# A change to a kernel

A Trainium2 kernel in Tile. Each change is traced through the code before it is run; then its result is given, and at the end why.

## The inputs

From the reference program:

~~~python
D_MODEL = 1024
BATCH = 1
SEQ = 512
DEPTH = 1
CHUNK = 64
Q_BLOCK = 128
N_META = 16
SB_HEADS = 8
SB_HEAD_DIM = 64
GLA_HEADS = 4
GLA_HEAD_DK = 128
GLA_HEAD_DV = 256
GATE_RANK = 16
GATE_TAU = 16.0
D_FF = 2816
CONV_W = 3
N_BRANCHES = 2
EPS = 1e-6
SB_WIDTH = SB_HEADS * SB_HEAD_DIM
GLA_K_WIDTH = GLA_HEADS * GLA_HEAD_DK
GLA_V_WIDTH = GLA_HEADS * GLA_HEAD_DV
IN_WIDTHS = (SB_WIDTH, SB_WIDTH, SB_WIDTH, GLA_K_WIDTH, GLA_K_WIDTH, GLA_V_WIDTH, GLA_V_WIDTH, GATE_RANK, N_BRANCHES * D_MODEL)
IN_TOTAL = 3 * SB_WIDTH + 2 * GLA_K_WIDTH + 2 * GLA_V_WIDTH + GATE_RANK + N_BRANCHES * D_MODEL
kernel_name = "hybrid_stickbreak_gla_convffn_block"
_drawn_inputs = setup_inputs
def setup_inputs(seed: int = 0) -> dict:
    key = jax.random.key(seed)
    ks = jax.random.split(key, 20)
    f32 = jnp.float32
    def nrm(k, shape, scale):
        return jax.random.normal(k, shape, f32) * scale
    def gain(k, n):
        return 1.0 + 0.02 * jax.random.normal(k, (DEPTH, n), f32)
    return {
        "x": nrm(ks[0], (BATCH, SEQ, D_MODEL), 1.0),
        "meta_tokens": nrm(ks[1], (N_META, D_MODEL), 1.0),
        "norm_mix_pre": gain(ks[2], D_MODEL),
        "w_in": nrm(ks[3], (DEPTH, D_MODEL, IN_TOTAL), D_MODEL ** -0.5),
        "w_gk_up": nrm(ks[4], (DEPTH, GATE_RANK, GLA_K_WIDTH), GATE_RANK ** -0.5),
        "b_gk": nrm(ks[5], (DEPTH, GLA_K_WIDTH), 0.1),
        "gla_head_norm": gain(ks[6], GLA_HEAD_DV),
        "w_sb_out": nrm(ks[7], (DEPTH, SB_WIDTH, D_MODEL), SB_WIDTH ** -0.5),
        "w_gla_out": nrm(ks[8], (DEPTH, GLA_V_WIDTH, D_MODEL), GLA_V_WIDTH ** -0.5),
        "w_o": nrm(ks[9], (DEPTH, D_MODEL, D_MODEL), D_MODEL ** -0.5),
        "norm_mix_post": gain(ks[10], D_MODEL),
        "norm_ffn_pre": gain(ks[11], D_MODEL),
        "w_ffn_up": nrm(ks[12], (DEPTH, D_MODEL, D_FF), D_MODEL ** -0.5),
        "w_ffn_gate": nrm(ks[13], (DEPTH, D_MODEL, D_FF), D_MODEL ** -0.5),
        "conv_w": nrm(ks[14], (DEPTH, CONV_W, D_FF), CONV_W ** -0.5),
        "conv_b": nrm(ks[15], (DEPTH, D_FF), 0.02),
        "w_ffn_down": nrm(ks[16], (DEPTH, D_FF, D_MODEL), D_FF ** -0.5),
        "norm_ffn_post": gain(ks[17], D_MODEL),
    }
def setup_inputs(seed=0):
    import zlib
    import numpy as np
    out = dict(_drawn_inputs(seed))
    spreads = {}
    factors = {'gla_head_norm': 4.892,
     'norm_mix_post': 3.547,
     'norm_ffn_pre': 3.407,
     'conv_b': 4.79,
     'norm_ffn_post': 4.973}
    for name, (base, spread) in spreads.items():
        noise = np.random.default_rng([zlib.crc32(name.encode()), seed]).standard_normal(out[name].shape)
        drawn = base * np.exp(spread * noise) if base else spread * noise
        out[name] = __import__('jax').numpy.asarray(drawn.astype(out[name].dtype))
    for name, factor in factors.items():
        out[name] = (out[name] * factor).astype(out[name].dtype)
    return out
~~~

## The kernel

This version passes the check below. Parts that the changes do not touch are left out, as marked.

~~~python
import math
from contextlib import ExitStack
import concourse.bass as bass
import concourse.tile as tile
from concourse import mybir
from concourse.masks import make_identity
from concourse._compat import with_exitstack
F32 = mybir.dt.float32
F32R = mybir.dt.float32r
I32 = mybir.dt.int32
AF = mybir.ActivationFunctionType
ALU = mybir.AluOpType
PSUM = bass.MemoryType.PSUM
P = 128
D = 1024
KT = D // P
NM = 16
SEQ = 512
T = NM + SEQ
SPLIT = 272
T0 = 14
TQ = T - T0
ALL = ((0, SPLIT), (SPLIT, T))
LATE = ((T0, SPLIT), (SPLIT, T))
OUTS = ((0, SPLIT - T0), (SPLIT - T0, TQ))
FFNS = ((0, 256), (256, TQ))
SBH, SBD = 8, 64
GH, GK, GV = 4, 128, 256
RANK = 16
FF = 2816
FT = FF // P
EPS = 1e-6
SET_LN_EXP = 6
C_SBQ, C_SBK, C_SBV = 0, 512, 1024
C_GQ, C_GK, C_GV, C_GR, C_LR = 1536, 2048, 2560, 3584, 4608
C_MSB, C_MGLA = 4624, 5648
WIDTHS = (KT, GV // P, KT, KT, (NM - T0) * KT, 4 * FT)
CHUNKS = [(0, 128), (128, 128), (256, 128), (384, 128), (512, 16)]
WARM = 6
GA = 3
CUT = (8, 16)
EARLY = 3
WIDE, LEVELS = (64, 32), (16, 8, 4, 2, 1)
@with_exitstack
def block_kernel(ctx: ExitStack, tc: tile.TileContext, by_feature, x, meta_tokens, norm_mix_pre, w_in, w_gk_up, b_gk,
                 gla_head_norm, w_sb_out, w_gla_out, w_o, norm_mix_post, norm_ffn_pre, w_ffn_up,
                 w_ffn_gate, conv_w, conv_b, w_ffn_down, norm_ffn_post, out):
    nc = tc.nc
    pe, act, dve, pool, sp = nc.tensor, nc.scalar, nc.vector, nc.gpsimd, nc.sync
    x = x[0]
    out = out[0]
    w_in, w_gk_up, w_sb_out, w_gla_out, w_o = w_in[0], w_gk_up[0], w_sb_out[0], w_gla_out[0], w_o[0]
    w_up, w_gate, w_down = w_ffn_up[0], w_ffn_gate[0], w_ffn_down[0]
    conv_w = conv_w[0]
    psm = ctx.enter_context(tc.tile_pool(name="psm", bufs=2, space=PSUM))
    pss = ctx.enter_context(tc.tile_pool(name="pss", bufs=2, space=PSUM))
    cst = ctx.enter_context(tc.tile_pool(name="cst", bufs=1))
    wp = ctx.enter_context(tc.tile_pool(name="wp", bufs=3))
    def mmt(name):
        return psm.tile([P, 1024], F32, tag="mm", name=name)
    def pst(name, tag="s"):
        return pss.tile([P, 512], F32, tag=tag, name=name)
    def f32(ap):
        return ap.bitcast(F32)
    last_raw = [None]
    def load_w(src, nk, name, hi_out=None, lo_out=None, lo_eng=pool, into=None):
        ncol = src.shape[-1]
        raw = wp.tile([P, nk, ncol], F32, tag="raw", name=f"raw_{name}")
        sp.dma_start(raw, src)
        last_raw[0] = raw
        if hi_out is None:
            hi_out = (into or wp).tile([P, nk, ncol], F32R, tag="wh", name=f"wh_{name}", bufs=2)
            lo_out = (into or wp).tile([P, nk, ncol], F32R, tag="wl", name=f"wl_{name}", bufs=2)
        act.copy(hi_out, raw)
        lo_eng.tensor_tensor(out=lo_out, in0=raw, in1=f32(hi_out), op=ALU.subtract)
        return hi_out, lo_out
    def cols(w, c0, n=P):
        return w[:, c0 : c0 + n].rearrange("(k p) m -> p k m", p=P)
    def wrows(w, k0, nk, c0, c1):
        return w[k0 * P : (k0 + nk) * P, c0:c1].rearrange("(k p) m -> p k m", p=P)
    def proj(w, xh, xl, segs, name, apart=False):
        wh, wl = w
        nk, m = wh.shape[1], wh.shape[2]
        (l0, l1), (_, l2) = segs
        pt = mmt(f"pt_{name}")
        segs = [(pt[:m, 512 - l1 + l0 : 512], l0, l1), (pt[:m, 512 : 512 + l2 - l1], l1, l2)]
        steps = [(k, a, b) for k in range(nk) for a, b in ((wh, xh), (wh, xl), (wl, xh))]
        for grp in ([[s] for s in segs] if apart else [segs]):
            for n, (k, a, b) in enumerate(steps):
                for dst, lo, hi in grp:
                    pe.matmul(dst, a[:, k, :], b[:, k, lo:hi], start=n == 0, stop=n == len(steps) - 1)
        return pt[:m, 512 - l1 + l0 : 512 + l2 - l1]
    last_exp = [None]
    def rstd_of(pl, ss, n, name, between=None):
        shp = list(ss.shape)
        r0 = pl.tile(shp, F32, tag=f"rs_r{shp[1]}", name=f"r0_{name}")
        act.activation(r0, ss, AF.Ln, scale=1.0 / n, bias=epst[: shp[0]])
        last_exp[0] = act.activation(r0, r0, AF.Exp, scale=-0.5)
        v = pl.tile(shp, F32, tag=f"rs_v{shp[1]}", name=f"v_{name}")
        dve.tensor_scalar(out=v, in0=ss, scalar1=-0.5 / n, scalar2=-0.5 * EPS, op0=ALU.mult, op1=ALU.add)
        if between:
            between()
        a = pl.tile(shp, F32, tag=f"rs_a{shp[1]}", name=f"a_{name}")
        if shp[1] == 1:
            dve.tensor_scalar(out=a, in0=v, scalar1=r0, scalar2=r0, op0=ALU.mult, op1=ALU.mult)
        else:
            dve.tensor_tensor(out=a, in0=r0, in1=r0, op=ALU.mult)
            dve.tensor_tensor(out=a, in0=a, in1=v, op=ALU.mult)
        dve.scalar_tensor_tensor(out=a, in0=a, scalar=1.5, in1=r0, op0=ALU.add, op1=ALU.mult)
        return a
    last_low = [None]
    def split(hi, lo, src):
        act.copy(hi, src)
        last_low[0] = dve.tensor_tensor(out=lo, in0=src, in1=f32(hi), op=ALU.subtract)
    def split_v(hi, lo, src):
        dve.tensor_copy(hi, src)
        dve.tensor_tensor(out=lo, in0=src, in1=f32(hi), op=ALU.subtract)
    def tables(n):
        return act.add_instruction(mybir.InstLoadActFuncSet(
            act_func_set_id=n, name=nc.get_next_instruction_name(), engine=mybir.EngineType.Activation, ins=[], outs=[]))
    def sigmoid(pl, x, m, nm, bufs=1, tag="lse", out=None):
        e = pl.tile(list(x.shape), F32, tag=tag, name=f"lse{nm}", bufs=bufs)
        act.activation(e, x, AF.Abs)
        if m is not None:
            dve.tensor_scalar(out=m, in0=x, scalar1=0.0, scalar2=None, op0=ALU.min)
        act.activation(e, e, AF.Exp, scale=-1.0)
        act.activation(e, e, AF.Ln, bias=1.0)
        if m is not None:
            dve.tensor_tensor(out=e, in0=m, in1=e, op=ALU.subtract)
        else:
            dve.scalar_tensor_tensor(out=e, in0=x, scalar=0.0, in1=e, op0=ALU.min, op1=ALU.subtract)
        out = e if out is None else out
        act.activation(out, e, AF.Exp)
        return out
    epst = cst.tile([P, 1], F32, name="epst")
    dve.memset(epst, EPS)
    tables(SET_LN_EXP)
    ident = cst.tile([P, P], F32, name="ident")
    make_identity(nc, ident)
    tri = cst.tile([P, P], F32R, name="tri")
    neg1 = cst.tile([P, P], F32R, name="neg1")
    ucum = cst.tile([P, P], F32, name="ucum")
    bf = cst.tile([P, sum(WIDTHS)], F32, name="bf")
    gT, ghT, g1T, g2T, mT, cw = (bf[:, sum(WIDTHS[:i]) : sum(WIDTHS[: i + 1])] for i in range(len(WIDTHS)))
    mT = mT.rearrange("p (t k) -> p t k", k=KT)
    cw = cw.rearrange("p (r m) -> p r m", m=FT)
    p1 = ExitStack()
    ph = p1.enter_context(tc.tile_pool(name="ph", bufs=1))
    hnh = ph.tile([P, KT, T], F32R, name="hnh")
    hnl = ph.tile([P, KT, T], F32R, name="hnl")
    last_yg = [None]
    last_hi = [None]
    def split_g(pl, hi, lo, src, g, nm, lo_eng=dve):
        y = pl.tile([P, *src.shape[1:]], F32, tag="yg", name=f"yg{nm}", bufs=4)
        last_yg[0] = dve.tensor_tensor(out=y, in0=src, in1=g.unsqueeze(2).broadcast_to(list(src.shape)), op=ALU.mult)
        last_hi[0] = act.copy(hi, y)
        return lo_eng.tensor_tensor(out=lo, in0=y, in1=f32(hi), op=ALU.subtract)
    def diagonal(pl, r, n, nm):
        d = pl.tile([P, P], F32, tag="dr", name=f"dr{nm}", bufs=2)
        dve.tensor_scalar(out=d[:n, :n], in0=ident[:n, :n], scalar1=r, scalar2=None, op0=ALU.mult)
        return d[:n, :n]
    with tc.tile_pool(name="p0", bufs=2, side="right") as p0:
        xts = {i: p0.tile([P, D], F32, name=f"xt{i}", bufs=1) for i in range(1, 5)}
        gbc = p0.tile([P, D], F32, name="gbc", bufs=1)
        xm = p0.tile([P, P], F32, name="xm", bufs=1)
        sp.dma_start(xts[1], x[0:P, :])
        sp.dma_start(gbc, norm_mix_pre[0].partition_broadcast(P))
        sp.dma_start(xts[2], x[P : 2 * P, :])
        sp.dma_start(xm, meta_tokens.rearrange("t (k p) -> (t k) p", p=P))
        sp.dma_start(bf, by_feature)
        def warm(n, nm):
            tp = pst(f"warm{nm}", "z")
            for _ in range(n):
                pe.matmul(tp[:, :P], ident, ident, start=True, stop=True)
        warm(10, 0)
        same = p0.tile([P, P], F32, name="same", bufs=1)
        pool.memset(same, 1.0)
        sv = same.rearrange("p (t k) -> p t k", k=KT)
        pool.affine_select(out=sv, in_=sv, compare_op=ALU.is_ge, fill=0.0, base=0, pattern=[[-KT, NM], [0, KT]], channel_multiplier=1)
        sel = pool.affine_select(out=sv, in_=sv, compare_op=ALU.is_ge, fill=0.0, base=KT - 1, pattern=[[KT, NM], [0, KT]], channel_multiplier=-1)
        def stats(i, after=None):
            xt = xts.get(i, xm)
            junk = p0.tile([P, D], F32, tag="junk", name=f"junk{i}", bufs=1)
            ss = p0.tile([P, 1], F32, tag="ss", name=f"ss{i}")
            with tc.issue_after(after.ins) if after else ExitStack():
                act.activation(junk[:, : xt.shape[1]], xt, AF.Square, accum_out=ss)
            if not i:
                tp = pst("ssm")
                pe.matmul(tp[:, :1], same, ss, start=True, stop=True)
                ss = tp[:, :1]
            return diagonal(p0, rstd_of(p0, ss, D, f"in{i}"), P, f"in{i}")
        def turned(i, dr):
            if not i:
                tp = pst("tpm")
                last_tp[0] = pe.matmul(tp[:, :P], xm, dr, start=True, stop=True)
                split_g(p0, hnh[:, :, :NM], hnl[:, :, :NM], tp[:, :P].rearrange("p (t k) -> p k t", k=KT), gT, "m")
                return
            t = slice(NM + (i - 1) * P, NM + i * P)
            for b in range(2):
                tp = pst(f"tp{i}_{b}", "sz"[i % 2])
                for k in range(4):
                    c = (4 * b + k) * P
                    last_tp[0] = pe.matmul(tp[:, k * P : (k + 1) * P], xgs[i][:, c : c + P], dr, start=True, stop=True)
                ks = slice(4 * b, 4 * b + 4)
                tp = tp.rearrange("p (k t) -> p k t", k=4)
                last_hi[0] = act.copy(hnh[:, ks, t], tp)
                last_yg[0] = dve.tensor_tensor(out=hnl[:, ks, t], in0=tp, in1=f32(hnh[:, ks, t]), op=ALU.subtract)
        xgs = {}
        def gained_x(i):
            xgs[i] = p0.tile([P, D], F32, tag="xg", name=f"xg{i}")
            return dve.tensor_tensor(out=xgs[i], in0=xts[i], in1=gbc, op=ALU.mult)
        last_tp = [None]
        gained_x(1)
        d1 = stats(1)
        gained_x(2)
        d2 = stats(2, last_exp[0])
        turned(1, d1)
        d0 = stats(0, last_exp[0])
        turned(2, d2)
        with tc.issue_after(last_exp[0].ins):
            first = {"k": load_w(cols(w_in, C_GK), KT, "gk0", lo_eng=dve)}
        for i in (3, 4):
            sp.dma_start(xts[i], x[(i - 1) * P : i * P, :])
        turned(0, d0)
        with tc.issue_after(last_tp[0].ins):
            warm(WARM, 1)
        first_half = last_hi[0], last_yg[0]
        with tc.issue_after(first_half[0].ins), tc.issue_after(first_half[1].ins):
            first["q"] = load_w(cols(w_in, C_GQ), KT, "gq0", lo_eng=dve)
            gained_x(3)
            d3 = stats(3)
            gained_x(4)
            d4 = stats(4)
        turned(3, d3)
        turned(4, d4)
    p2 = ExitStack()
    po_ = p2.enter_context(tc.tile_pool(name="po_", bufs=1, side="right"))
    oh = po_.tile([P, 8, TQ], F32R, name="oh")
    ol = po_.tile([P, 8, TQ], F32R, name="ol")
    pst_ = p2.enter_context(tc.tile_pool(name="stg", bufs=1, side="right"))
    def sb_proj(j):
        r = []
        for nm, c0 in (("k", C_SBK), ("q", C_SBQ), ("v", C_SBV)):
            t = pst_.tile([P, T], F32, tag=nm, name=f"raw_{nm}{j}")
            act.copy(t, proj(load_w(cols(w_in, c0 + j * P), KT, f"s{nm}{j}"), hnh, hnl, ALL, f"s{nm}{j}"))
            r.append(t)
        return r
    with ExitStack() as pgs:
        pgc = pgs.enter_context(tc.tile_pool(name="pgc", bufs=1))
        G = pgc.tile([P, 5, 512], F32, name="G")
        with tc.tile_pool(name="plr", bufs=2) as plr:
            wst = plr.tile([P, KT, 48], F32R, name="wst", bufs=1)
            pool.memset(f32(wst), 0.0)
            rlr = plr.tile([P, KT, RANK], F32, name="rlr", bufs=1)
            sp.dma_start(rlr, cols(w_in, C_LR, RANK))
            with tc.issue_after(last_exp[0].ins):
                act.copy(wst[:, :, 0:RANK], rlr)
            with ExitStack():
                wst_lo = pool.tensor_tensor(out=wst[:, :, 32 : 32 + RANK], in0=rlr, in1=f32(wst[:, :, 0:RANK]), op=ALU.subtract)
            wg = plr.tile([P, 512], F32R, name="wg", bufs=1)
            pool.memset(f32(wg), 0.0)
            rwg = plr.tile([RANK, 512], F32, name="rwg", bufs=1)
            sp.dma_start(rwg, w_gk_up)
            with tc.issue_after(last_yg[0].ins):
                for q in (0, 32, 96):
                    dve.tensor_copy(wg[q : q + RANK, :], rwg)
                dve.tensor_tensor(out=wg[64 : 64 + RANK, :], in0=rwg, in1=f32(wg[0:RANK, :]), op=ALU.subtract)
            bbc = plr.tile([P, 512], F32, name="bbc", bufs=1)
            sp.dma_start(bbc, b_gk[0].partition_broadcast(P))
            gst = plr.tile([P, T], F32R, name="gst", bufs=1)
            pool.memset(f32(gst), 0.0)
            for lo, hi in ALL:
                lr = pst(f"lr{lo}", "z")[:, : hi - lo]
                for k in range(KT):
                    for b, xx in enumerate((hnh, hnl)):
                        pe.matmul(lr[:48], wst[:, k, :], xx[:, k, lo:hi], start=k == 0 and b == 0, stop=k == KT - 1 and b == 1)
                act.copy(gst[0:RANK, lo:hi], lr[0:RANK])
                act.copy(gst[64 : 64 + RANK, lo:hi], lr[0:RANK])
                act.copy(gst[96 : 96 + RANK, lo:hi], lr[32 : 32 + RANK])
                dve.tensor_tensor(out=gst[32 : 32 + RANK, lo:hi], in0=lr[0:RANK], in1=f32(gst[0:RANK, lo:hi]), op=ALU.subtract)
            for c, (t, n) in enumerate(CHUNKS):
                pc = pst(f"pg{c}", "sz"[c % 2])
                pe.matmul(pc[:n], gst[:, t : t + n], wg, start=True, stop=True)
                X = plr.tile([P, 512], F32, tag="X", name=f"X{c}", bufs=5)
                dve.tensor_tensor(out=X[:n], in0=pc[:n], in1=bbc[:n], op=ALU.add)
                e = plr.tile([P, 512], F32, tag="e", name=f"e{c}", bufs=5)
                act.activation(e[:n], X[:n], AF.Abs)
                act.activation(e[:n], e[:n], AF.Exp, scale=-1.0)
                act.activation(e[:n], e[:n], AF.Ln, bias=1.0)
                dve.scalar_tensor_tensor(out=G[:n, c, :], in0=X[:n], scalar=0.0, in1=e[:n], op0=ALU.min, op1=ALU.subtract)
        mk = {}
        mkd = pgc.tile([P, T], F32, name="mkd")
        for h in LEVELS:
            with tc.issue_after(wst_lo.ins):
                m = pgc.tile([P, 264], F32, name=f"mk{h}")
# ... lines 296 to 301 left out
                if h <= 8:
# ... lines 303 to 305 left out
                    pool.affine_select(out=vt, in_=vt, compare_op=ALU.is_ge, fill=0.0, base=h - 1,
                                       pattern=[[2 * h, 8 // h], [0, h]], channel_multiplier=-1)
                with tc.issue_after(last_yg[0].ins):
                    dve.tensor_copy(m[:, 64:256].rearrange("p (c t) -> p c t", c=3), m[:, :64].unsqueeze(1).broadcast_to([P, 3, 64]))
                mk[h] = m
        with tc.issue_after(wst_lo.ins):
            pool.memset(mkd, 1.0)
            pool.affine_select(out=mkd[:, 512:], in_=mkd[:, 512:], compare_op=ALU.is_equal, fill=0.0, base=0,
                               pattern=[[-1, 16]], channel_multiplier=1)
        with tc.issue_after(last_yg[0].ins):
            dve.tensor_copy(mkd[:, :512].rearrange("p (c t) -> p c t", c=4), ident.unsqueeze(1).broadcast_to([P, 4, P]))
        with tc.issue_after(wst_lo.ins):
            tmpc = pgc.tile([P, P], F32, name="tmpc")
# ... lines 319 to 324 left out
        def gla_proj(h):
            r = []
            for nm, c0, sc in (("k", C_GK + h * P, 1.0), ("q", C_GQ + h * P, GK ** -0.5)):
                w = first[nm] if h == 0 else load_w(cols(w_in, c0), KT, f"g{nm}{h}")
                pt = proj(w, hnh, hnl, ALL, f"g{nm}{h}", apart=h == 0)
                t = pgc.tile([P, T], F32, tag=f"g{nm}", name=f"g{nm}{h}", bufs=2)
                act.mul(t, pt, sc)
                r.append(t)
            vT = pgc.tile([P, 2, T], F32, tag="gv", name=f"gv{h}", bufs=2)
            for u in range(2):
                pt = proj(load_w(cols(w_in, C_GV + (2 * h + u) * P), KT, f"gv{h}_{u}", lo_eng=pool if h or u else dve), hnh, hnl, ALL, f"gv{h}_{u}")
                act.copy(vT[:, u, :], pt)
            return (*r, vT)
        pg = pgs.enter_context(tc.tile_pool(name="pg", bufs=1))
        kts = [pg.tile([P, T], F32, name=f"kt{i}") for i in range(2)]
        for kt in kts:
            pool.memset(kt, 0.0)
        def gla(h, k, q, vT):
            pt = mmt(f"cum{h}")
            for c, (t, n) in enumerate(CHUNKS):
                pe.matmul(pt[:, t : t + n], G[:n, c, h * P : (h + 1) * P], ucum[:n, :n], start=True, stop=True)
            cum = pg.tile([P, T], F32, tag="cum", name=f"cum{h}", bufs=1)
            act.copy(cum, pt[:, :T])
            attT = pg.tile([P, T], F32, tag="attT", name=f"attT{h}", bufs=1)
            pool.memset(attT, 0.0)
            pt = mmt(f"dg{h}")
            for c, (t, n) in enumerate(CHUNKS):
                pe.matmul(pt[:n, t : t + n], k[:, t : t + n], q[:, t : t + n], start=True, stop=True)
            for rows, c in ((P, slice(0, 512)), (16, slice(512, T))):
                dve.copy_predicated(attT[:rows, c], mkd[:rows, c].bitcast(I32), pt[:rows, c])
            def factors(lv, n, kt):
                nb = n // (2 * lv)
                cv = cum[:, :n].rearrange("p (b l) -> p b l", l=2 * lv)
                Dt = pg.tile([P, T], F32, tag="D", name=f"D{h}_{lv}", bufs=2)
# ... lines 359 to 362 left out
                qt = pg.tile([P, 264], F32, tag="qt", name=f"qt{h}_{lv}", bufs=2)
# ... lines 364 to 395 left out
            ah = pg.tile([P, T], F32R, tag="ah", name=f"ah{h}", bufs=1)
            al = pg.tile([P, T], F32R, tag="al", name=f"al{h}", bufs=1)
            split(ah, al, attT)
            vh = pg.tile([P, 5, GV], F32R, tag="vh", name=f"vh{h}", bufs=1)
            vl = pg.tile([P, 5, GV], F32R, tag="vl", name=f"vl{h}", bufs=1)
            for c0, ncs in ((0, 2), (2, 2), (4, 1)):
                tp = pst(f"vt{h}_{c0}")
                n = CHUNKS[c0][1]
                for c in range(ncs):
                    t = CHUNKS[c0 + c][0]
                    for u in range(2):
                        pe.transpose(tp[:n, (2 * c + u) * P : (2 * c + u + 1) * P], vT[:, u, t : t + n], ident)
                tv = tp[:n, : ncs * GV].rearrange("p (c v) -> p c v", c=ncs)
                split(vh[:n, c0 : c0 + ncs, :], vl[:n, c0 : c0 + ncs, :], tv)
            eq = pg.tile([P, T], F32, tag="D", name=f"eq{h}", bufs=2)
            act.activation(eq[:, P:], cum[:, P:], AF.Exp)
            dve.tensor_tensor(out=eq[:, P:], in0=eq[:, P:], in1=q[:, P:], op=ALU.mult)
            qh = pg.tile([P, T - P], F32R, tag="qh", name=f"qh{h}", bufs=1)
            ql = pg.tile([P, T - P], F32R, tag="ql", name=f"ql{h}", bufs=1)
            split(qh, ql, eq[:, P:])
            el = pg.tile([P, 4], F32, tag="el", name=f"el{h}", bufs=2)
            cc = cum[:, :512].rearrange("p (c t) -> p c t", c=4)
            act.activation(el.unsqueeze(2), cc[:, :, P - 1 : P], AF.Exp)
            kd = pg.tile([P, T], F32, tag="D", name=f"kd{h}", bufs=2)
# ... lines 420 to 424 left out
            for c in range(4):
                pe.transpose(tp[:, c * P : (c + 1) * P], kd[:, c * P : (c + 1) * P], ident)
            kh = pg.tile([P, 512], F32R, tag="kh", name=f"kh{h}", bufs=1)
            kl = pg.tile([P, 512], F32R, tag="kl", name=f"kl{h}", bufs=1)
            split(kh, kl, tp)
            ob = pg.tile([P, 5, GV], F32, tag="ob", name=f"ob{h}", bufs=1)
            ss = pg.tile([P, 5], F32, tag="ss", name=f"gss{h}", bufs=2)
            dve.memset(ss, 1.0)
            junk = pg.tile([P, GV], F32, tag="gj", name=f"gj{h}", bufs=1)
            S = None
            for c, (t, n) in enumerate(CHUNKS):
# ... lines 436 to 444 left out
                if c < 4:
# ... lines 446 to 449 left out
                    Sn = pg.tile([P, GV], F32, tag="S", name=f"S{h}_{c}", bufs=2)
# ... lines 451 to 454 left out
                    S = Sn
                    Sh = pg.tile([P, GV], F32R, tag="Sh", name=f"Sh{h}_{c}", bufs=2)
                    Sl = pg.tile([P, GV], F32R, tag="Sl", name=f"Sl{h}_{c}", bufs=2)
                    split_v(Sh, Sl, S)
            r = rstd_of(pg, ss, GV, f"o{h}")
            sr = pg.tile([P, 2, TQ], F32, tag="sr", name=f"sr{h}", bufs=2)
            for u in (2 * h, 2 * h + 1):
                pt = proj(load_w(cols(w_in, C_GR + u * P), KT, f"gr{u}"), hnh, hnl, LATE, f"gr{u}")
                v = sr[:, u - 2 * h, :]
                act.copy(v, pt)
                e = sigmoid(pg, v, None, f"r{u}")
                dve.scalar_tensor_tensor(out=v, in0=v, scalar=ghT[:, u - 2 * h : u - 2 * h + 1], in1=e, op0=ALU.mult, op1=ALU.mult)
            for c0, ncs in ((0, 2), (2, 2), (4, 1)):
# ... lines 468 to 474 left out
                lo = max(t, T0)
                d = (slice(None), slice(2 * h, 2 * h + 2), slice(lo - T0, e - T0))
                g = pg.tile([P, 2, 256], F32, tag="gated", name=f"gated{h}_{c0}", bufs=1)[:, :, : e - lo]
                dve.tensor_tensor(out=g, in0=tp.rearrange("p (u t) -> p u t", u=2)[:, :, lo - t : e - t], in1=sr[:, :, lo - T0 : e - T0], op=ALU.mult)
# ... lines 479 to 483 left out
    pm = p1.enter_context(tc.tile_pool(name="pm", bufs=1))
    sbh = pm.tile([P, 4, T], F32R, name="sbh")
    sbl = pm.tile([P, 4, T], F32R, name="sbl")
    tg = pm.tile([P, 8, TQ], F32, name="tg")
    with tc.tile_pool(name="pa", bufs=1) as pa:
        def sb_parts(j, k, q, v):
            ks = pa.tile([P, 2, T], F32R, tag="ks", name=f"ks{j}")
            qh = pa.tile([P, 2, T], F32R, tag="qh", name=f"qh{j}")
            ql = pa.tile([P, 2, T], F32R, tag="ql", name=f"ql{j}")
# ... lines 493 to 501 left out
            vs = pa.tile([P, 5, 2, P], F32R, tag="vs", name=f"vs{j}")
            for c0, ncs, rows in ((0, 4, P), (4, 1, 16)):
                tp = pst(f"svt{j}_{c0}")
                for c in range(ncs):
                    pe.transpose(tp[:rows, c * P : (c + 1) * P], v[:, (c0 + c) * P : (c0 + c) * P + rows], ident)
                tv = tp[:rows, : ncs * P].rearrange("p (c h d) -> p c h d", c=ncs, h=2)
                split(vs[:rows, c0 : c0 + ncs, :, 0:64], vs[:rows, c0 : c0 + ncs, :, 64:128], tv)
            return ks, qh, ql, vs
        def logits(dst, w, hd, ks, qs, st):
            for i in range(2):
                pe.matmul(dst, w[0][:, hd, ks], w[1 + i][:, hd, qs], start=st and i == 0, stop=False, skip_group_check=True)
        def softplus(z, n, rows, nm, i):
            e = pa.tile([P, 512], F32, tag="e", name=f"e{nm}", bufs=2)
            act.activation(e[:rows, :n], z, AF.Abs)
            act.activation(e[:rows, :n], e[:rows, :n], AF.Exp, scale=-1.0)
            act.activation(e[:rows, :n], e[:rows, :n], AF.Ln, bias=1.0)
            v = pa.tile([P, 512], F32, tag="v", name=f"v{nm}", bufs=2)
            dve.scalar_tensor_tensor(out=v[:rows, :n], in0=z, scalar=0.0, in1=e[:rows, :n], op0=ALU.max, op1=ALU.add)
            return v
        def strict(ap, base, pattern):
            pool.affine_select(out=ap, in_=ap, compare_op=ALU.is_ge, fill=0.0, base=base, pattern=pattern, channel_multiplier=-1)
        def parts(src, tag, nm, rows, n, shape, bufs=1):
            hi = pa.tile(shape, F32R, tag=tag + "h", name=f"{tag}h{nm}", bufs=bufs)
            lo = pa.tile(shape, F32R, tag=tag + "l", name=f"{tag}l{nm}", bufs=bufs)
            split_v(hi[:rows, :n], lo[:rows, :n], src)
            return hi, lo
        def two(dst, lhs, hl, c1):
            for i in range(2):
                pe.matmul(dst, lhs, hl[i][c1], start=False, stop=False, skip_group_check=True)
        def weights(z, rows, n, nm, masks, tag, bufs, later=()):
            w = pa.tile([P, 512], F32, tag="w", name=f"w{nm}", bufs=2)
            act.activation(w[:rows, :n], z, AF.Exp)
            masks(w)
            for c, f in later:
                dve.tensor_tensor(out=w[:rows, c], in0=w[:rows, c], in1=f, op=ALU.mult)
            return parts(w[:rows, :n], tag, nm, rows, n, [P, n], bufs)
        def passed(nm, vp, rows, n, cs, tag):
            s = pst(f"s{nm}")[:, :n]
            for i in range(2):
                pe.matmul(s, neg1[:rows, :], vp[i][:rows, cs], start=i == 0, stop=i == 1)
            e = pa.tile([P, n], F32, tag=f"E{tag}", name=f"E{nm}")
            act.activation(e, s, AF.Exp)
            return e
        def sb(j, ks, qh, ql, vs):
            qk = (ks, qh, ql)
            S = slice
            o32 = pa.tile([P, T], F32, tag="o32", name=f"o32_{j}")
# ... lines 549 to 567 left out
            def mask3(w):
                w = w[:, :288].rearrange("p (h t) -> p h t", h=2)
                strict(w[:, :, :P], -1, [[0, 2], [1, P]])
                dve.tensor_tensor(out=w[:, :, P:], in0=w[:, :, P:], in1=e4, op=ALU.mult)
# ... lines 572 to 578 left out
            def add_halves(hd, src, t0, n):
                lo = pa.tile([64, 512], F32, tag="lo", name=f"lo{j}_{hd}_{t0}")
                act.copy(lo[:, :n], src[64:128])
                dve.tensor_tensor(out=o32[64 * hd : 64 * hd + 64, t0 : t0 + n], in0=src[0:64], in1=lo[:, :n], op=ALU.add)
            for hd in range(2):
                add_halves(hd, pm16[:, 16 * hd : 16 * hd + 16], 0, 16)
            for hd in range(2):
# ... lines 586 to 604 left out
                po = pst(f"po{j}_{hd}")
                first = True
                for i, t, wt in reversed(wts):
                    for b in wt:
                        pe.matmul(po[:, t - NM :], vs[:, i, hd, :], b, start=first, stop=False, skip_group_check=True)
                        first = False
                for b in w3:
                    pe.matmul(po[:, 384 - NM :], vs[:, 3, hd, :], b[:, 144 * hd : 144 * hd + 144], start=False, stop=False, skip_group_check=True)
# ... lines 613 to 616 left out
        def gated_gla(j):
            pt = proj(load_w(cols(w_in, C_MGLA + j * P), KT, f"mg{j}"), hnh, hnl, LATE, f"mg{j}")
            e = sigmoid(pa, pt, tg[:, j, :], f"g{j}")
            pt = proj(load_w(cols(w_gla_out, j * P), 8, f"go{j}"), oh, ol, OUTS, f"go{j}")
            dve.tensor_tensor(out=tg[:, j, :], in0=pt, in1=e, op=ALU.mult)
        for j in range(4):
# ... lines 623 to 630 left out
        pe_ = p2.enter_context(tc.tile_pool(name="pe_", bufs=1, side="right"))
        gates, mh, ml = {}, {}, {}
        def gate_sb(j):
            gates[j] = pe_.tile([P, TQ], F32, tag=f"mh{j}", name=f"gate{j}")
            m = pe_.tile([P, TQ], F32, tag=f"ml{j}", name=f"min{j}")
            pt = proj(load_w(cols(w_in, C_MSB + j * P), KT, f"ms{j}"), hnh, hnl, LATE, f"ms{j}")
            sigmoid(pe_, pt, m, f"s{j}", 2, out=gates[j])
        for j in range(8):
            gate_sb(j)
    pr = p2.enter_context(tc.tile_pool(name="pr", bufs=1, side="right"))
    woh = pr.tile([P, 8, 512], F32R, name="woh")
    wol = pr.tile([P, 8, 512], F32R, name="wol")
    m2 = pr.tile([P, 8, NM - T0], F32, name="m2")
    acc = pr.tile([P, NM - T0, D], F32, name="acc")
    def accumulate(k0, c):
        for kk in range(2):
            for t in range(NM - T0):
                w, m = last_raw[0][:, kk, :], m2[:, k0 + kk, t : t + 1]
                if k0 + kk:
                    dve.scalar_tensor_tensor(out=acc[:, t, c], in0=w, scalar=m, in1=acc[:, t, c], op0=ALU.mult, op1=ALU.add)
                else:
                    dve.tensor_scalar(out=acc[:, t, c], in0=w, scalar1=m, scalar2=None, op0=ALU.mult)
    for j in range(8):
        e = pr.tile([P, TQ], F32, tag="e", name=f"mix{j}", bufs=2)
        pt = proj(load_w(cols(w_sb_out, j * P), 4, f"so{j}"), sbh, sbl, LATE, f"so{j}")
        dve.tensor_tensor(out=e, in0=pt, in1=gates[j], op=ALU.mult)
        dve.tensor_tensor(out=e, in0=e, in1=tg[:, j, :], op=ALU.add)
        mh[j] = pe_.tile([P, TQ], F32R, tag=f"mh{j}", name=f"mh{j}")
        ml[j] = pe_.tile([P, TQ], F32R, tag=f"ml{j}", name=f"ml{j}")
        split(mh[j], ml[j], e)
        dve.tensor_copy(m2[:, j, :], e[:, : NM - T0])
        if j % 2:
            load_w(wrows(w_o, j - 1, 2, 512, D), 2, f"o{j}", hi_out=woh[:, j - 1 : j + 1, :], lo_out=wol[:, j - 1 : j + 1, :])
            accumulate(j - 1, slice(512, D))
    p1.close()
    p3 = ExitStack()
    pf = p3.enter_context(tc.tile_pool(name="pf", bufs=1))
    hb = pf.tile([P, 4, D], F32, name="hb")
    dr = ctx.enter_context(tc.tile_pool(name="dr", bufs=1, space=bass.MemoryType.DRAM))
    hbd = dr.tile([4, P, D], F32, name="hbd")
    pn = p3.enter_context(tc.tile_pool(name="pn", bufs=1))
    h2h = pn.tile([P, KT, TQ], F32R, name="h2h")
    h2l = pn.tile([P, KT, TQ], F32R, name="h2l")
    wx = p3.enter_context(tc.tile_pool(name="wx", bufs=1))
    with tc.tile_pool(name="pw", bufs=1) as pw:
        g1bc = pw.tile([P, D], F32, name="g1bc")
        act.dma_start(g1bc, norm_mix_post[0].partition_broadcast(P))
        xr = pw.tile([P, 4, D], F32, name="xr")
        act.dma_start(xr, x.rearrange("(i p) d -> p i d", p=P))
        sq = pw.tile([P, 5, 2], F32, name="sq")
        sq2 = pw.tile([P, 5, 2], F32, name="sq2")
        def gained(i, pt, hf):
            c = slice(hf * 512, hf * 512 + 512)
            junk = pw.tile([P, 512], F32, tag="junk", name=f"wj{i}_{hf}")
            act.activation(junk, pt, AF.Square, accum_out=sq[:, i, hf : hf + 1])
            dve.tensor_tensor(out=hb[:, i - 1, c], in0=pt, in1=g1bc[:, c], op=ALU.mult)
        def whole(i, sq, nm):
            ss = pw.tile([P, 1], F32, tag="ss", name=f"{nm}{i}", bufs=2)
            dve.tensor_tensor(out=ss, in0=sq[:, i, 0:1], in1=sq[:, i, 1:2], op=ALU.add)
            return rstd_of(pw, ss, D, f"{nm}{i}")
        last_ht = {}
        def normed(i):
            t, h, xi = slice((i - 1) * P, i * P), hb[:, i - 1, :], xr[:, i - 1, :]
            r = whole(i, sq, "mix")
            for hf in range(2):
                c = slice(hf * 512, hf * 512 + 512)
                dve.scalar_tensor_tensor(out=h[:, c], in0=h[:, c], scalar=r, in1=xi[:, c], op0=ALU.mult, op1=ALU.add)
                junk = pw.tile([P, 512], F32, tag="junk", name=f"wk{i}_{hf}")
                act.activation(junk, h[:, c], AF.Square, accum_out=sq2[:, i, hf : hf + 1])
            dr = diagonal(pw, whole(i, sq2, "ffn"), P, f"ffn{i}")
            for b in range(2):
# ... lines 702 to 707 left out
        def mini():
# ... lines 709 to 714 left out
            def rstd(src, nm):
                s = pw.tile([P, KT, nt], F32, tag="msq", name=f"msq{nm}")
                act.activation(s, src, AF.Square)
                tp = pst(f"ms{nm}")
                yield
                pe.matmul(tp[:, : nt * KT], ones, s.rearrange("p k t -> p (k t)"), start=True, stop=True)
                ss = pw.tile([P, nt], F32, tag="mss", name=f"mss{nm}")
                dve.tensor_reduce(out=ss, in_=tp[:, : nt * KT].rearrange("p (k t) -> p t k", t=nt), op=ALU.add, axis=mybir.AxisListType.X)
                return rstd_of(pw, ss, D, nm).unsqueeze(1).broadcast_to([P, KT, nt])
            h = pw.tile([P, KT, nt], F32, name="hm")
# ... lines 725 to 727 left out
            g = pw.tile([P, KT, nt], F32, name="hmg")
# ... lines 729 to 732 left out
        ones = pw.tile([P, P], F32, name="ones")
        pool.memset(ones, 1.0)
        pos = [mmt("wo01"), mmt("wo23")]
        d0 = [pos[i // 2][:, (i % 2) * 512 : (i % 2) * 512 + 512] for i in range(4)]
        for k in range(8):
            if k % 2 == 0:
                wh, wl = load_w(wrows(w_o, k, 2, 0, 512), 2, f"oa{k}")
                accumulate(k, slice(0, 512))
            a, b = wh[:, k % 2, :], wl[:, k % 2, :]
            for i in range(4):
                t = slice(i * P + NM - T0, i * P + P + NM - T0)
                for q, (m, w) in enumerate(((mh, a), (mh, b), (ml, a))):
                    pe.matmul(d0[i], m[k][:, t], w, start=k == 0 and q == 0, stop=k == 7 and q == 2)
        last_mm = [None]
        def second(i):
            t = (i - 1) * P + NM - T0
            ops = [(m[k][:, t : t + P], w[:, k, :]) for k in range(8) for m, w in ((mh, woh), (mh, wol), (ml, woh))]
            pt = pst(f"wob{i}", "z")
            for q, (a, b) in enumerate(ops):
                after = sum(q >= c for c in CUT) if i == 4 else 0
                with tc.issue_after(last_ht[after].ins) if after else ExitStack():
                    last_mm[0] = pe.matmul(pt, a, b, start=q == 0, stop=q == len(ops) - 1)
            return pt
        gained(1, second(1), 1)
        for i in (1, 2, 3, 4):
            gained(i, d0[i - 1], 0)
        m = mini()
        for i in (2, 3, 4):
            pt = second(i)
            if i > 2:
                with tc.issue_after(last_mm[0].ins):
                    next(m)
            gained(i, pt, 1)
            normed(i - 1)
            if i == GA:
                late = last_exp[0]
        next(m)
        normed(4)
# ... lines 771 to 773 left out
    NP, HT = FT // 2, SEQ // 2
    pq = ctx.enter_context(tc.tile_pool(name="pq", bufs=1, side="right"))
    S2, A12, A22, S4, S3 = range(5)
    As = pq.tile([P, 5, NP, HT], F32, name="As")
    A11 = pq.tile([P, 2, NP, HT], F32R, tag="first", name="A11")
    S1 = pq.tile([P, 2, NP, HT], F32R, tag="second", name="S1")
    with tc.tile_pool(name="pu", bufs=2) as pu:
        for m in range(FT):
            pt = proj(load_w(cols(w_up, m * P), KT, f"up{m}", into=wx if m % 2 else None), h2h, h2l, FFNS, f"up{m}", apart=m < 2)
            if m % 2 == 0:
                yp = pu.tile([P, 3, HT], F32, tag="yp", name=f"yp{m}", bufs=1)
                y = yp[:, 0:2, :].rearrange("p s t -> p (s t)")
                dst = y
            else:
                y = pu.tile([P, SEQ], F32, tag="y", name=f"cy{m}", bufs=1)
# ... lines 789 to 794 left out
            last_gelu = act.activation(y, y, AF.Gelu_apprx_tanh)
            with tc.issue_after(late.ins) if m < 2 else ExitStack():
                wh, wl = load_w(cols(w_gate, m * P), KT, f"ga{m}", into=wx if m % 2 else None)
            pg_ = pst(f"ga{m}", "z")
            for lo, hi in ((0, 256), (256, 512)) if m < 2 else ((0, 512),):
# ... lines 800 to 813 left out
            dve.tensor_tensor(out=As[:, S4, p, :], in0=As[:, S2, p, :], in1=As[:, A12, p, :], op=ALU.add)
    with tc.issue_after(last_gelu.ins):
        tables(SET_LN_EXP)
    p3.close()
    with tc.tile_pool(name="pd", bufs=1, reuse_waits="tile") as pd:
        wd = w_down.rearrange("(q s p) m -> s p q m", s=2, p=P)
        HC = D // 2
        CH = [(q, min(2, NP - q)) for q in range(0, NP, 2)]
        p1 = pd.tile([P, 2, HC], F32, name="p1")
        yb = pd.tile([P, 4, D], F32, name="yb")
        g3bc = pd.tile([P, D], F32, name="g3bc")
        junk = pd.tile([P, HC], F32, name="dj")
        ssq = pd.tile([P, 4, 2], F32, name="ssq")
        tw = pd.tile([P, NP, HC], F32, name="tw")
        L, R = slice(0, HC), slice(HC, D)
        def block(s, c, q, nk):
            return wd[s][:, q : q + nk, c]
        def raw_of(s, c, q, nk, nm):
            r = wp.tile([P, nk, HC], F32, tag="raw", name=f"raw_{nm}{q}")
            last_raw[0] = sp.dma_start(r, block(s, c, q, nk))
            return r
        turn = [0]
        def product(nm, operand, source, dsts, first, last, beside=None, apart=False):
            ops, mm = [], [None, None]
            for n, (q, nk) in enumerate(CH):
                src = source(q, nk)
                pl_ = pd if turn[0] % 4 > 1 else wp
                turn[0] += 1
                wh = pl_.tile([P, nk, HC], F32R, tag="wh", name=f"wh_{nm}{q}", bufs=2)
                wl = pl_.tile([P, nk, HC], F32R, tag="wl", name=f"wl_{nm}{q}", bufs=2)
# ... lines 844 to 853 left out
                for i, k, j, a, b in ops:
                    with tc.issue_after(mm[0].ins) if apart and i and n == len(CH) - 1 else ExitStack():
                        mm[i] = pe.matmul(dsts[i], a, b, start=first and k == 0 and j == 0, stop=last and k == NP - 1 and j == 2, skip_group_check=True)
                ops = []
        def whole(o):
            return lambda q, nk, nm: (o[:, 0, q : q + nk, :], o[:, 1, q : q + nk, :])
        def late_split(o):
            def of(q, nk, nm):
                sh = pd.tile([P, nk, HT], F32R, tag="sh", name=f"sh_{nm}{q}", bufs=2)
                sl = pd.tile([P, nk, HT], F32R, tag="sl", name=f"sl_{nm}{q}", bufs=2)
                split(sh, sl, As[:, o, q : q + nk, :])
                return sh, sl
            return of
        def plain(s, c, nm):
            return lambda q, nk: raw_of(s, c, q, nk, nm)
        def add(c, nm, q, nk):
            r = c(q, nk)
            t = tw[:, q : q + nk, :]
            dve.tensor_tensor(out=t, in0=t, in1=r, op=ALU.add)
            return t
        def kept(t):
            return lambda q, nk: t[:, q : q + nk, :]
        def by_transfer(t, s, c):
            return lambda n, q, nk: pool.dma_start(out=t[:, q : q + nk, :], in_=block(s, c, q, nk), accum_op=ALU.add)
        def halves(t):
            return [t[:, i * HC : i * HC + HC] for i in range(2)]
        def square(i, src, h):
            act.activation(junk, src, AF.Square, accum_out=ssq[:, i, h : h + 1])
        def gain(i, src, c):
            dve.tensor_tensor(out=yb[:, i, c], in0=src, in1=g3bc[:, c], op=ALU.mult)
        def finish(i, c, src):
            s1 = pd.tile([P, 1], F32, tag="s1", name=f"s1_{i}", bufs=2)
            dve.tensor_reduce(out=s1, in_=ssq[:, i, :], op=ALU.add, axis=mybir.AxisListType.X)
            r = rstd_of(pd, s1, D, f"out{i}", lambda: gain(i, src, c))
            for hf in range(2):
                c = slice(hf * HC, hf * HC + HC)
                dve.scalar_tensor_tensor(out=yb[:, i, c], in0=yb[:, i, c], scalar=r, in1=hbr[:, i, c], op0=ALU.mult, op1=ALU.add)
                (sp if hf else act).dma_start(out[i * P : (i + 1) * P, c], yb[:, i, c])
        first = {q: raw_of(0, L, q, nk, "p1") for q, nk in CH[:EARLY]}
        act.dma_start(g3bc, norm_ffn_post[0].partition_broadcast(P))
        for q, nk in [c for pair in zip(CH[EARLY:], CH[:EARLY]) for c in pair]:
            sp.dma_start(tw[:, q : q + nk, :], block(0, L, q, nk))
        def later(*jobs):
            def of(n, q, nk):
                for job in jobs:
                    job(n, q, nk)
            return of
        def t1(n, q, nk):
            add(plain(0, R, "t1"), "t1", q, nk)
        def t2(shift):
            def of(n, q, nk):
                if 0 <= n + shift < len(CH):
                    add(kept(tv), "t2", *CH[n + shift])
            return of
        def t4(odd):
            def of(n, q, nk):
                if n % 2 == odd:
                    r = raw_of(1, L, q, nk, "t4")
                    with tc.issue_after(last_low[0].ins):
                        add(lambda q, nk: r, "t4", q, nk)
            return of
        qa = [pst("dA0"), pst("dA1", "z")]
        product("p1", whole(A11), lambda q, nk: first.get(q, tw[:, q : q + nk, :]), qa, True, True, t1)
        tv = pq.tile([P, NP, HC], F32, tag="first", name="tv")
        for q, nk in CH:
            sp.dma_start(tv[:, q : q + nk, :], block(1, R, q, nk))
        for i in range(2):
            act.copy(p1[:, i, :], qa[i])
        qd = halves(mmt("dD"))
        product("p5", whole(S1), kept(tw), qd, True, True, t2(-3))
        for i in range(2):
            act.copy(yb[:, 2 + i, R], qd[i])
        qb = halves(mmt("dB"))
        product("p6", late_split(S2), kept(tw), qb, True, True, t2(3))
        for i in range(2):
            dve.tensor_tensor(out=yb[:, i, R], in0=qb[i], in1=p1[:, i, :], op=ALU.add)
        product("p3", late_split(S4), kept(tv), qd, False, True, later(by_transfer(tv, 0, R), t4(0)))
        hbr = pq.tile([P, 2 * NP * HT], F32, tag="second", name="hbr")[:, : 4 * D].rearrange("p (i d) -> p i d", d=D)
# ... lines 932 to 936 left out
        for i in range(2):
# ... lines 938 to 941 left out
            gain(2 + i, o[:, R], R)
        with tc.issue_after(last_raw[0].ins):
            for i in (2, 3, 0, 1):
                sp.dma_start(hbr[:, i, :], hbd[i])
        qe = [pst("dE0"), pst("dE1", "z")]
        product("p4", late_split(A22), kept(tw), qe, True, True)
# ... lines 948 to 956 left out
_INS = ["x", "meta_tokens", "norm_mix_pre", "w_in", "w_gk_up", "b_gk", "gla_head_norm", "w_sb_out", "w_gla_out", "w_o",
        "norm_mix_post", "norm_ffn_pre", "w_ffn_up", "w_ffn_gate", "conv_w", "conv_b", "w_ffn_down", "norm_ffn_post"]
_OUTS = [((1, SEQ, D), "float32")]
def kernel(**inputs):
# ... lines 961 to 967 left out
    f = {n: _np.asarray(inputs[n]) for n in _INS}
    parts = [f["norm_mix_pre"][0], f["gla_head_norm"][0], f["norm_mix_post"][0], f["norm_ffn_pre"][0], f["meta_tokens"][T0:],
             f["conv_w"][0], f["conv_b"][0]]
    f["by_feature"] = _np.concatenate([col(a) for a in parts], axis=1)
    for name in ["by_feature"] + _INS:
        a = _np.ascontiguousarray(f[name])
        arrays[f"in_{name}_dram"] = a
        args.append(nc.dram_tensor(f"in_{name}_dram", a.shape, mybir.dt.from_np(a.dtype), kind="ExternalInput").ap())
    for i, (shape, dtype) in enumerate(_OUTS):
        args.append(nc.dram_tensor(f"out_{i}_dram", shape, mybir.dt.from_np(_np.dtype(dtype)), kind="ExternalOutput").ap())
    with _tile.TileContext(nc, schedule_with_timeline_sim=True) as tc:
        block_kernel(tc, *args)
    r = _run(nc, [arrays], core_ids=[0])
    return r.results[0]["out_0_dram"]
~~~

## The check

Each version is built for the chip and then run in the instruction-level simulator with its race detector on. The run must end, and the outputs must be finite and agree with the reference within bounds. A version can fail by a data race, a semaphore race, a deadlock, NaN or inf, wrong values, a read of memory that it has not written, or a refusal by the build. The simulator fills memory that was never written with NaN and refuses most reads of bytes that still belong to an earlier tile. Tile gives a tile its slot at its first write; tiles of one tag take their slots in the order in which the code first writes them, while other ready work may be reordered; a deadlock over slots is found when the kernel is built.

## Change 1, to the kernel above

~~~diff
--- before.py
+++ after.py
@@ -155,24 +155,30 @@
         last_yg[0] = dve.tensor_tensor(out=y, in0=src, in1=g.unsqueeze(2).broadcast_to(list(src.shape)), op=ALU.mult)
         last_hi[0] = act.copy(hi, y)
         return lo_eng.tensor_tensor(out=lo, in0=y, in1=f32(hi), op=ALU.subtract)
+    last_dr = [None]
     def diagonal(pl, r, n, nm):
         d = pl.tile([P, P], F32, tag="dr", name=f"dr{nm}", bufs=2)
-        dve.tensor_scalar(out=d[:n, :n], in0=ident[:n, :n], scalar1=r, scalar2=None, op0=ALU.mult)
+        last_dr[0] = dve.tensor_scalar(out=d[:n, :n], in0=ident[:n, :n], scalar1=r, scalar2=None, op0=ALU.mult)
         return d[:n, :n]
     with tc.tile_pool(name="p0", bufs=2, side="right") as p0:
         xts = {i: p0.tile([P, D], F32, name=f"xt{i}", bufs=1) for i in range(1, 5)}
-        gbc = p0.tile([P, D], F32, name="gbc", bufs=1)
         xm = p0.tile([P, P], F32, name="xm", bufs=1)
-        sp.dma_start(xts[1], x[0:P, :])
-        sp.dma_start(gbc, norm_mix_pre[0].partition_broadcast(P))
-        sp.dma_start(xts[2], x[P : 2 * P, :])
+        g1 = p0.tile([1, D], F32, name="g1", bufs=1)
         sp.dma_start(xm, meta_tokens.rearrange("t (k p) -> (t k) p", p=P))
+        sp.dma_start(g1, norm_mix_pre)
         sp.dma_start(bf, by_feature)
+        for i in (1, 2):
+            sp.dma_start(xts[i], x[(i - 1) * P : i * P, :])
         def warm(n, nm):
             tp = pst(f"warm{nm}", "z")
             for _ in range(n):
                 pe.matmul(tp[:, :P], ident, ident, start=True, stop=True)
-        warm(10, 0)
+        warm(6, 0)
+        one1 = p0.tile([1, P], F32, name="one1", bufs=1)
+        dve.memset(one1, 1.0)
+        gbc = mmt("gbc")
+        for hf in range(2):
+            pe.matmul(gbc[:, hf * 512 : hf * 512 + 512], one1, g1[:, hf * 512 : hf * 512 + 512], start=True, stop=True)
         same = p0.tile([P, P], F32, name="same", bufs=1)
         pool.memset(same, 1.0)
         sv = same.rearrange("p (t k) -> p t k", k=KT)
@@ -210,18 +216,18 @@
             xgs[i] = p0.tile([P, D], F32, tag="xg", name=f"xg{i}")
             return dve.tensor_tensor(out=xgs[i], in0=xts[i], in1=gbc, op=ALU.mult)
         last_tp = [None]
+        turned(0, stats(0))
         gained_x(1)
         d1 = stats(1)
-        gained_x(2)
+        with tc.issue_after(last_dr[0].ins):
+            gained_x(2)
         d2 = stats(2, last_exp[0])
         turned(1, d1)
-        d0 = stats(0, last_exp[0])
+        with tc.issue_after(last_exp[0].ins), tc.issue_after(last_dr[0].ins):
+            first = {"k": load_w(cols(w_in, C_GK), KT, "gk0", lo_eng=dve)}
         turned(2, d2)
-        with tc.issue_after(last_exp[0].ins):
-            first = {"k": load_w(cols(w_in, C_GK), KT, "gk0", lo_eng=dve)}
         for i in (3, 4):
             sp.dma_start(xts[i], x[(i - 1) * P : i * P, :])
-        turned(0, d0)
         with tc.issue_after(last_tp[0].ins):
             warm(WARM, 1)
         first_half = last_hi[0], last_yg[0]
~~~

### Trace

1. The diff, in order.
 - `diagonal` records its `dve.tensor_scalar` in `last_dr`.
 - `gbc` leaves SBUF pool p0, and `g1` [1, 1024] arrives there.
 - The sync queue order becomes xm, g1, bf, x1, x2.
 - `warm(10, 0)` becomes `warm(6, 0)`, tag "z".
 - `one1` [1, 128] is set by DVE.
 - `gbc = mmt("gbc")` takes tag "mm" (two PSUM banks), written by two matmuls.
 - `turned(0, stats(0))` moves to the front; `gained_x(2)` gets an order edge.
 - The "gk0" load moves before `turned(2, d2)` and gets a second edge.
 - The old `d0` line and `turned(0, d0)` go.

2. `last_dr`. Every use comes after a `diagonal` call: the first use follows `d1 = stats(1)`, and `stats(0)` ran before that. The stored value is a builder's return, used as `.ins` just as `last_yg[0]` (also a DVE builder) is. It is never None when read.

3. `g1`. `sp.dma_start(g1, norm_mix_pre)` fills `g1`, of shape [1, 1024]. The input is `gain(ks[2], D_MODEL)`, shape (DEPTH, n) = (1, 1024), and the prologue's `[0]` lines do not touch `norm_mix_pre`. The shapes agree, and all 1024 elements on partition 0 are written before the matmuls read them. Per partition the pool loses 4096 bytes (`gbc`) and gains 4096 (`g1`; a one-row tile still reserves its bytes everywhere) plus 512 (`one1`). The growth is small.

4. Broadcast matmul. `pe.matmul(gbc[:, hf*512 : hf*512+512], one1, g1[...], start=True, stop=True)`: the stationary operand is [1, 128], the moving one [1, 512], and the output [128, 512]. K = 1, both operands start at partition 0, both are F32 in SBUF, and the output is in PSUM.
 - hf = 0 covers bytes 0..2047, one bank; hf = 1 covers 2048..4095, the next.
 - out[p, c] = 1.0 * g1[0, c], so every partition holds the gain row, which is what `partition_broadcast(P)` gave.
 - Each half opens its own group in its own bank, so neither clears bits that the other needs. Nothing accumulates over stale data.
 - `one1` is fully written by `dve.memset(one1, 1.0)` before the read, and Tile tracks that dependency.
 The fp32 product with 1.0 loses nothing the check could see; the same kind of fp32 product carries x through `dr`.

5. DVE reading PSUM. `gained_x`: `in0=xts[i], in1=gbc`, output `xgs[i]` in SBUF. Could this be two PSUM inputs? `xts` is in p0, SBUF, so there is one, which the Trainium skill's PSUM page allows for VectorE. The read covers two banks in one instruction; its advanced-details page says trn2 permits reading several banks so. No GpSimd instruction or DMA touches `gbc`: its only readers are the four `gained_x` calls on `dve`.

6. PSUM space. psm: 2 slots of 4096 bytes = 4 banks. pss: tags "s" and "z", 2 slots each of 2048 bytes = 4 banks. Total 8, unchanged, since `gbc` uses an existing tag.

7. Does `gbc` holding one of the two "mm" slots block something? `gbc` takes the first slot, and its last reader is `gained_x(4)`. The next printed "mm" tiles come from `proj`, after p0's block. The first of them can take the second slot, while the next needs `gbc` released. `gained_x(4)` needs: the x4 DMA; `gbc`; the order edge to `last_yg` of `turned(2)`; and an xg slot, such as xg2's after `turned(2)`'s matmuls. None of these needs a later "mm" tile. No mmt call lies inside p0 other than `gbc`. The wait resolves.

8. PSUM tags "s" and "z". "s" in first-write order: ssm, tpm, tp2_0, tp2_1, then tp4. The ssm slot frees when Ln and `v` have read it, both ahead of the diagonal; tpm frees after its `yg` multiply. "z": warm0, tp1_0, tp1_1, warm1, tp3_0, tp3_1. warm0 has no reader and frees after six matmuls; tp1_0 and tp1_1 free at their copy and subtract. Each wait points backwards in the code.

9. SBUF tags with two slots. "dr": dr0, dr1, dr2, dr3, dr4.
 - dr2 can take the slot of dr0, released by the tpm matmul; `turned(0, ...)` is now traced before it.
 - dr3 can take the slot of dr1, released by `turned(1)`; dr4 that of dr2, released by `turned(2)`. Both are traced before those stats.
 "xg": xg3 can take xg1's slot, released by `turned(1)`, and xg4 that of xg2, released by `turned(2)`. "ss" and the `rs_*` tags die within each stats call at or before the diagonal. "junk" has one slot, written only by ACT squares. No tile is overwritten while a reader is outstanding.

10. The moved mini tile. `stats(0)` takes `xts.get(0, xm)` = xm, [128, 128]. Its matmul reads `same`, written by the memset and two affine_selects traced above. `turned(0)` uses xm, dr and `gT` (in `bf`, whose DMA is traced earlier) and writes columns 0..15 of hnh and hnl. `turned(1)` writes 16..143 and `turned(2)` 144..271, disjoint. Could `turned` meet an unset name? `last_tp = [None]` stands one line above the call, and `xgs` is not read for i = 0.

11. Order edges and cycles.
 - `gained_x(2)` is DVE, placed behind diagonal 1. That diagonal needs stats 1 only, not xg2.
 - stats 2's Square is behind Exp 1 on ACT.
 - The "gk0" load: `act.copy` goes behind Exp 2 and the `dve` subtract behind diagonal 2. Exp 2 and diagonal 2 need x2, a "dr" slot such as dr0's and work of the earlier stats, and neither reads the load. The `sp` DMA gets no edge, since the edges bind only the engine of `ins`.
 - `turned(2)` comes after the load in the code, but the load does not depend on it.
 - `first_half` is now the last hnh copy and hnl subtract of `turned(2)`. Those need xg2, dr2 and "s" slots, while the fenced block holds "gq0", gained 3/4 and stats 3/4. No path runs back.
 - `warm(WARM, 1)` follows the last matmul of `turned(2)`; its "z" slot can come from tp1_0, independent of it.
 Step 7's "order edge" for `gained_x(4)` is this same fence, so it ends in finished work.

12. Removed waits. `last_exp` and `last_yg`, read later in the plr block, are set finally by stats 4 and `turned(4)`, as earlier. The old fences were order hints for scheduling; data dependencies come from Tile's access tracking, so no data wait disappears. Closing p0 frees `g1` and `one1` after their PE reads under the same tracking.

13. Bank conflicts. PE writes `gbc`, then DVE reads it, ordered as a same-tile dependency. While `gbc` is live, other PE writes go to different banks, because two live tiles share none. The later reuse of its slot waits for `gained_x(4)`.

14. Weighing. The parts of `gla` left out do not bear on p0, and no fault surfaced in the printed lines. The riskiest new access is the DVE read of `gbc` from a PSUM slot kept across the whole input phase. It is closed by `gained_x(4)` being traced before any further `mmt` call and depending only on earlier work. The K = 1 matmul comes next, closed by its shapes and by the memset of `one1`. The forecast is a pass; what doubt remains is over slot timing in the scheduler.

Verdict before the run: it passes the check (chance of passing: 90 in 100).

### Result

The version passed the check.

## Why change 1 passed

A near version read memory that it had not written, or went out of bounds:

~~~text
RuntimeError: Attempt to read data for sbuf tensor bf_78 (id: 11) accessed memory that's uninitialized
~~~

From that version to this one:

~~~diff
--- before.py
+++ after.py
@@ -167,4 +167,5 @@
         sp.dma_start(xm, meta_tokens.rearrange("t (k p) -> (t k) p", p=P))
         sp.dma_start(g1, norm_mix_pre)
+        sp.dma_start(bf, by_feature)
         for i in (1, 2):
             sp.dma_start(xts[i], x[(i - 1) * P : i * P, :])
@@ -226,5 +227,4 @@
             first = {"k": load_w(cols(w_in, C_GK), KT, "gk0", lo_eng=dve)}
         turned(2, d2)
-        sp.dma_start(bf, by_feature)
         for i in (3, 4):
             sp.dma_start(xts[i], x[(i - 1) * P : i * P, :])
~~~

The easiest place to break is the move of `turned(0, stats(0))` to the front. Its `split_g(..., gT, "m")` multiplies by `gT`, a slice of `bf`, and `bf` has one writer, `sp.dma_start(bf, by_feature)`. Here that line stands before `warm(6, 0)`, so Tile records the load first and makes the DVE multiply wait for it.

In the near version the load stands after `turned(2, d2)`, while the mini tile's multiply is already traced. Tile tracks dependencies in the order of the code, so no earlier write exists for that read to wait on. The message names `bf_78` and uninitialized memory. It does not name the reading instruction; that is likely the multiply by `gT`, the first use of `bf` in the printed code.

The kernel before the change was protected twice: it loaded `bf` ahead of `warm(10, 0)` and called `turned(0, d0)` only after `turned(2, d2)`. The check's statement and the message give the fault, a read of memory that was not written; that the order of the code decides it is borne out by the two versions, which differ only in where the load stands.

The new `gbc` is sound as well: two 512-column fp32 groups in two banks, read only by `gained_x` on VectorE, one PSUM input each.

The trace in hindsight. The forecast was right. Step 10 decided it: it named `gT` as part of `bf` and noted that the load is traced earlier, which is exactly what the near version loses. Step 14 ranked the long-held `gbc` slot as the riskiest access and left `bf` out, though the near run failed at `bf`. The pass settles the doubt over slot timing in the build, and shows the K = 1 matmul and the two-bank read accepted by the build and the simulator; a run on a chip is not run.

To carry over. When a consumer is moved to the front of a Tile kernel, list every tile it reads, slices under other names such as `gT` of `bf` included, and check that each load still stands above it in the code.
